# A change to a kernel

A Trainium2 kernel in raw Bass. Each change is traced through the code before it is run; then its result is given, and at the end why.

## The inputs

From the reference program:

~~~python
D_MODEL = 1024
BATCH = 1
SEQ = 256
DEPTH = 2
N_A_LAYERS = (DEPTH + 1) // 2
N_B_LAYERS = DEPTH - N_A_LAYERS
HEAD_DIM = 64
N_HEADS = D_MODEL // HEAD_DIM
N_KV = 4
GQA_R = N_HEADS // N_KV
KV_DIM = N_KV * HEAD_DIM
NUM_BUCKETS = 32
MAX_DISTANCE = 2048
CMP_BLOCK = 32
CMP_STRIDE = 16
CMP_HIDDEN = 256
SEL_BLOCK = 64
SEL_TOPN = 8
SEL_Q_CHUNK = 16
FORCE_BONUS = 100.0
WIN = 256
BAND_BLOCK = 128
DILATIONS = ((128, 1), (512, 4), (2048, 16))
N_DIL = len(DILATIONS)
FFN_HIDDEN = -(-8 * D_MODEL // (3 * 256)) * 256
RMS_EPS = 1e-6
NEG_INF = -1e30
A_IN_DIM = D_MODEL + 6 * KV_DIM + 3 * N_HEADS
B_Q_DIM = N_DIL * D_MODEL
SHARED_KV_DIM = N_DIL * 2 * KV_DIM
DEPTH_2 = 1
CHUNK = 64
Q_BLOCK = 128
A_HEADS = 8
A_HEAD_DIM = 64
A_WIDTH = A_HEADS * A_HEAD_DIM
IDX_HEADS = 4
IDX_DIM = 64
TOPK_MAX = 256
REL_BUCKETS = 32
REL_MAX_DIST = 128
SSM_GROUPS = 16
SSM_GROUP_CH = 16
SSM_WIDTH = SSM_GROUPS * SSM_GROUP_CH
SSM_STATE = 64
DT_MIN = 0.001
DT_MAX = 0.1
MEM_TOKENS = 256
def setup_inputs(seed=0):
    out = dict(first_inputs(seed))
    for name, value in second_inputs(seed + 1).items():
        if name != "x":
            out[name + "_2"] = value
    return out
def setup_inputs(seed=0):
    import zlib
    import numpy as np
    out = dict(_drawn_inputs(seed))
    spreads = {}
    factors = {'a_b_gate': 2.858,
     'a_pe_k': 4.849,
     'kv_norm': 2.996,
     'ffn1_norm_2': 4.311,
     'mix_norm_2': 3.569,
     'a_q_gain_2': 8.0,
     'a_k_gain_2': 8.0,
     'ssm_lambda_re_2': 64.0,
     'ssm_lambda_im_2': 27.008,
     'ssm_log_dt_2': 29.76,
     'ssm_b_re_2': 38.496,
     'ssm_b_im_2': 37.824,
     'ssm_c_re_2': 39.936,
     'ssm_c_im_2': 36.856,
     'mem_norm_2': 8.0,
     'm_q_gain_2': 8.0,
     'm_k_gain_2': 8.0,
     'ffn2_norm_2': 7.12,
     'final_norm_2': 7.801,
     'rel_bias_2': 3.456}
    for name, (base, spread) in spreads.items():
        noise = np.random.default_rng([zlib.crc32(name.encode()), seed]).standard_normal(out[name].shape)
        drawn = base * np.exp(spread * noise) if base else spread * noise
        out[name] = __import__('jax').numpy.asarray(drawn.astype(out[name].dtype))
    for name, factor in factors.items():
        out[name] = (out[name] * factor).astype(out[name].dtype)
    return out
~~~

## The kernel

This version passes the check below. Parts that the changes do not touch are left out, as marked.

~~~python
from contextlib import ExitStack
import math
import numpy as np
import concourse.bass as bass
from concourse import mybir
F32 = mybir.dt.float32
F32R = mybir.dt.float32r
ALU = mybir.AluOpType
ACT = mybir.ActivationFunctionType
AX_X = mybir.AxisListType.X
class Names:
    pass
P = 128
D = 1024
S = 256
TT = S // P
KT = D // P
# ... lines 18 to 20 left out
HEADS = 16
# ... lines 22 to 64 left out
def slot(n):
    return n % 3
# ... lines 67 to 112 left out
def load_unit(sp, m, n, parts):
    if n >= 3:
        sp.wait_ge(m.lo_done, n - 2)
    assert len(parts) == UNITS[n][1], (n, UNITS[n])
    for dst, src in parts:
        sp.dma_start(dst, src).then_inc(m.raw_landed[slot(n)], 16)
def split_hi(act, m, n):
# ... lines 120 to 124 left out
    act.activation(hi, raw, ACT.Copy).then_inc(m.hi_done, 1)
def split_lo(dve, m, n):
    w = UNITS[n][2]
    dve.wait_ge(m.hi_done, n + 1)
    hi, lo, raw = split_views(m, n, w)
    dve.tensor_tensor(lo, raw, hi.bitcast(F32), ALU.subtract).then_inc(m.lo_done, 1)
# ... lines 131 to 142 left out
def upper_rows(pe, out, rows_hi, wh, wl, start, stationary=True):
    for x, w in enumerate((wh, wl)):
        ins = pe.matmul(out, *((rows_hi, w) if stationary else (w, rows_hi)), start=start and x == 0, stop=False,
                        skip_group_check=True)
    return ins
def lower_rows(pe, out, rows_lo, wh, stationary=True):
    return pe.matmul(out, *((rows_lo, wh) if stationary else (wh, rows_lo)), start=False, stop=True,
                     skip_group_check=True)
def mm(pe, out, lhsT, rhs, start, stop=True):
    return pe.matmul(out, lhsT, rhs, start=start, stop=stop, skip_group_check=True)
ROW_NORMS = {0: (0, 0), 2: (1, 4), 5: (2, 12), 6: (3, 16)}
def norm_bank(m, k, b):
    return m.pb[{5: (0, 1, 3, 2), 6: (4, 5, 6, 7)}.get(k, (0, 1, 2, 3))[b]]
def norm_squares_scalar(act, m, k, src, junk, ready, tiles=range(TT)):
    sem, value, per_tile = ready
# ... lines 158 to 184 left out
    src = norm_bank(m, k, b)[:, (kt % 2) * S:(kt % 2 + 1) * S]
    return (turned_round(row), parities(src)) if (k, g) == (2, 1) else (row, src)
def norm_turned_scalar(act, m, k, g, outs, second=0, gains=False):
    if gains:
        act.wait_ge(m.s("gains_set"), 1)
    for b in range(4):
        act.wait_ge(m.s("norm_transposed"), 4 * ROW_NORMS[k][0] + b + 1)
        if second:
            act.wait_ge(m.s("norm_lo"), ROW_NORMS[k][1] + b + 1)
# ... lines 194 to 196 left out
        ins.then_inc(m.s("norm_hi"), 1)
# ... lines 198 to 207 left out
def norm_scale_vector(dve, m, k, src, out, t):
    dve.wait_ge(m.s("norm_root"), TT * ROW_NORMS[k][0] + t + 1)
# ... lines 210 to 213 left out
def norm_turned_vector(dve, m, k, g, outs, second=0):
    for b in range(4):
        dve.wait_ge(m.s("norm_hi"), ROW_NORMS[k][1] + second + b + 1)
# ... lines 217 to 221 left out
        ins.then_inc(m.s("norm_lo"), 1)
def norm_tensor(pe, m, k, src, tiles=range(TT), banks=range(4)):
# ... lines 224 to 239 left out
def wait_rows(pe, m, k, half):
    pe.wait_ge(m.s("norm_lo"), ROW_NORMS[k][1] + 2 * half + 2)
# ... lines 242 to 258 left out
    rows = tile_rows(m, r)
# ... lines 260 to 266 left out
        ins = pe.transpose(tile_bank(m, t, kt), rows[:, t, kt * P:(kt + 1) * P], m.IDENT[:, :])
        if kt % 2 == 1:
            ins.then_inc(m.s("tile_turned"), 1)
def tile_hi_scalar(act, m, r, t, kts=range(KT)):
    g = FFN_GAIN[r]
    for kt in kts:
        act.wait_ge(m.s("tile_turned"), 8 * r + 4 * t + kt // 2 + 1)
        ins = act.activation(m.HTH[:, kt, t * P:(t + 1) * P], tile_bank(m, t, kt), ACT.Copy,
                             scale=m.GC[:, g * KT + kt:g * KT + kt + 1])
# ... lines 276 to 312 left out
def tile_scales_gpsimd(pool, m, r, factor):
    step, ready = m.s("tile_root"), m.s("tile_scale")
# ... lines 315 to 334 left out
    pool.tensor_scalar(m.RH[:, :], q, 0.5 * math.sqrt(D), None, ALU.mult).then_inc(ready, 1)
    pool.tensor_tensor(m.RF[:, :], q, q, ALU.mult).then_inc(ready, 1)
    pool.wait_ge(ready, 3 * r + 2)
    pool.tensor_scalar(m.RF[:, :], m.RF[:, :], factor * D, None, ALU.mult).then_inc(ready, 1)
# ... lines 339 to 360 left out
def ffn_sync(sp, m, r, w_up, w_down):
# ... lines 362 to 367 left out
        at = bass.ds(s * FSTEP, FSTEP)
# ... lines 369 to 375 left out
    with sp.Fori(0, NSTEP - 2) as s:
        for j, parts in ((4, down_parts(n0 + 4, s)), (5, up_parts(n0 + 5, 0, s + 2)),
                         (6, up_parts(n0 + 6, 1, s + 2))):
            sp.wait_ge(m.lo_done, n0 + j - 2 + 3 * s)
# ... lines 380 to 385 left out
def turned(tiles, s):
    k = 2 if s is LAST else 0
    return tiles[:, k:k + 2, :].rearrange("p k t -> p (k t)")
def ffn_scalar(act, m, r):
    n0, f0 = first_unit(f"ffn{r}"), r * NSTEP
    up_done, th, tr, hi = (m.s(f"ffn_{x}") for x in ("up0", "tanh", "transposed", "hi"))
    def split(j, s):
# ... lines 393 to 395 left out
        act.activation(m.WH[:, slot(n0 + j), :], m.RAW[:, slot(n0 + j), :], ACT.Copy).then_inc(m.hi_done, 1)
    def gate(s, n):
        act.wait_ge(up_done, s + 1 + f0)
        act.activation(m.TH[:, 0, :], m.pb[0][:, 0:FSTEP], ACT.Tanh, scale=m.RH[:, 0:1]).then_inc(th, 1)
        act.wait_ge(m.unit_used, n)
        act.activation(m.TH[:, 1, :], m.pb[1][:, 0:FSTEP], ACT.Tanh, scale=m.RH[:, 1:2]).then_inc(th, 1)
    def turned_hi(s):
        act.wait_ge(tr, s + 1 + f0)
        act.activation(turned(m.OTH, s), m.pb[TR_BANK][:, :], ACT.Copy).then_inc(hi, 1)
# ... lines 405 to 430 left out
def ffn_vector(dve, m, r):
    n0, f0 = first_unit(f"ffn{r}"), r * NSTEP
    th, hi, lo, u, g = (m.s(f"ffn_{x}") for x in ("tanh", "hi", "lo", "silu", "gated"))
    def split(j, s):
        dve.wait_ge(m.hi_done, n0 + j + 1 + 3 * s)
        dve.tensor_tensor(m.WL[:, slot(n0 + j), :], m.RAW[:, slot(n0 + j), :],
                          m.WH[:, slot(n0 + j), :].bitcast(F32), ALU.subtract).then_inc(m.lo_done, 1)
# ... lines 438 to 470 left out
def ffn_tensor(pe, m, r, following=None):
    n0, f0 = first_unit(f"ffn{r}"), r * NSTEP
    up_done, g, tr, lo = (m.s(f"ffn_{x}") for x in ("up0", "gated", "transposed", "lo"))
    def up_half(s, j, e, half, first=False, free=None):
        pe.wait_ge(m.lo_done, n0 + j + half + 1 + e)
        sl = slot(n0 + j + half)
        for t in range(TT):
            if free is not None:
# ... lines 479 to 482 left out
            if first and half == 0:
                for k in range(4):
                    pe.wait_ge(m.s("tile_hi"), 8 * r + 4 * t + k // 2 + 1)
                    col = slice(k * 512, (k + 1) * 512)
                    upper_rows(pe, m.pb[t][:, :], m.HTH[:, k, tok], m.WH[:, sl, col], m.WL[:, sl, col], k == 0)
            for k in range(4):
# ... lines 489 to 492 left out
                if first and half == 0:
                    ins = lower_rows(pe, m.pb[t][:, :], m.HTL[:, k, tok], m.WH[:, sl, col])
                else:
                    ins = mm3(pe, m.pb[t][:, :], m.HTH[:, kt, tok], m.HTL[:, kt, tok],
                              m.WH[:, sl, col], m.WL[:, sl, col], kt == 0)
# ... lines 498 to 510 left out
    def down(s, j, e, start, tiles=range(TT)):
        sl = slot(n0 + j)
        gth, gtl = turned(m.OTH, s), turned(m.OTL, s)
        for t in tiles:
            if t == 0:
                pe.wait_ge(m.lo_done, n0 + j + 1 + e)
                pe.wait_ge(lo, s + 1 + f0)
            order = [(q, h) for q in range(2) for h in range(2)]
            if s is LAST and t == 1:
                order = [(q, h) for h in range(2) for q in range(2)]
            for q, h in order:
                if s is LAST and t == 1 and q == 1 and h == 1 and following is not None:
# ... lines 523 to 525 left out
                ins = mm3(pe, m.pb[DOWN_BANK + 2 * t + h][:, :], gth[:, tok], gtl[:, tok],
                          m.WH[:, sl, col], m.WL[:, sl, col], start and q == 0)
                if s is LAST and (t, q, h) in ((0, 1, 1), (1, 1, 0)):
# ... lines 529 to 551 left out
def residual_half(dve, m, factor, t, h):
    x = m.XR[:, t, h * 512:(h + 1) * 512]
    dve.scalar_tensor_tensor(out=x, in0=m.pb[DOWN_BANK + 2 * t + h][:, :],
                             scalar=1.0 if factor is None else factor[:, t:t + 1], in1=x, op0=ALU.mult, op1=ALU.add)\
# ... lines 556 to 585 left out
    for n, src in enumerate([i["a_q_gain_2"], i["a_k_gain_2"], i["m_q_gain_2"], i["m_k_gain_2"]]):
        for h in range(2):
            loads.append((m.HG[h * DH:(h + 1) * DH, n:n + 1], src.rearrange("a d -> d a")))
    for n, src in enumerate([i["a_pe_k"], i["a_pe_v"]]):
# ... lines 590 to 593 left out
        for n, src in enumerate([i["a_w2_k"], i["a_w2_v"]]):
# ... lines 595 to 597 left out
    for dst, src in loads:
        pool.dma_start(dst, src).then_inc(m.consts_in, 16)
def first_loads_scalar(act, m):
    i = m.i
    act.dma_start(m.IDENT[:, :], i["c_ident"]).then_inc(m.s("ident_in"), 16)
    act.dma_start(m.HOT, i["c_hot"]).then_inc(m.s("table_inputs_in"), 16)
# ... lines 604 to 607 left out
    for src, n in gains:
        rows = src.rearrange("(k p) -> k p", p=P) if len(src.shape) == 1 else src.rearrange("g (k p) -> (g k) p", p=P)
        act.dma_start(m.GROW[g * KT:(g + n) * KT, :], rows).then_inc(m.s("gains_in"), 16)
        g += n
def first_loads_gpsimd(pool, m):
    i = m.i
    pool.wait_ge(m.s("mask_row_set"), 1)
    pool.dma_start(m.RB[0:32, :], i["rel_bias"]).then_inc(m.s("table_rows_in"), 16)
# ... lines 616 to 619 left out
    for dst, src in ((m.A.W1K, i["a_w1_k"]), (m.A.W1V, i["a_w1_v"])):
        act.dma_start(dst, src[0].rearrange("(u p) n -> p u n", p=P)).then_inc(m.s("w1_in"), 16)
def setup_vector(dve, m):
    dve.memset(m.RB[:, :], NEG).then_inc(m.s("mask_row_set"), 1)
    dve.memset(m.NEGHALF[:, 0:2], -0.5).then_inc(m.s("neghalf_set"), 1)
    dve.memset(m.NEGHALF[:, 2:3], -1.0).then_inc(m.s("neghalf_set"), 1)
def gain_columns_vector(dve, m):
    dve.wait_ge(m.s("gains_turned"), 1)
    dve.tensor_copy(m.GC[:, :], m.pb[7][:, 0:72]).then_inc(m.s("gains_set"), 1)
def gain_columns_tensor(pe, m):
    pe.wait_ge(m.s("gains_in"), 16 * N_GAINS)
    pe.transpose(m.pb[7][:, 0:72], m.GROW[:, :], m.IDENT[0:72, 0:72]).then_inc(m.s("gains_turned"), 1)
def tables_tensor(pe, m, parts):
    w = W_ALL // 3
    if 0 in parts:
        pe.wait_ge(m.s("table_inputs_in"), 16)
        pe.wait_ge(m.s("table_rows_in"), 48)
    for c in parts:
        if c == 3:
            pe.wait_ge(m.s("gains_set"), 1)
            ins = mm(pe, m.pb[7][0:8, 0:W_IDX], m.RBI[:, :], m.HOTI, True)
        else:
            ins = mm(pe, m.pb[4 + c][0:HEADS, 0:w], m.RB[:, :], m.HOT[:, c * w:(c + 1) * w], True)
    ins.then_inc(m.s("tables_made"), 1)
def sliding(table, start, step, dims):
# ... lines 645 to 651 stand in the diff
            .then_inc(m.s("tables_copied"), 1)
    act.activation(m.TAB8, m.pb[7][0:8, 0:W_IDX], ACT.Copy).then_inc(m.s("tables_copied"), 1)
def class_blocks(c):
    return ((0, O_ODD + c * W_FOUR, 2), (2, O_WIDE, 2), (4, O_EVEN + c * W_FOUR, 2), (6, O_ODD + (c + 1) * W_FOUR, 2))
def tables_gpsimd(pool, m):
    pool.wait_ge(m.s("tables_copied"), 4)
    for copy in range(2):
        pool.dma_start(m.TD[copy], m.TAB16[:, O_NAT:O_NAT + W_NAT]).then_inc(m.s("tables_stored"), 16)
        pool.dma_start(m.TDI[copy], m.TAB8).then_inc(m.s("tables_stored"), 16)
    for c in range(2):
        for block, at, n in class_blocks(c):
            pool.dma_start(m.TDB[:, c, block:block + n, :], m.TAB16[:, at:at + n * W_FOUR])\
                .then_inc(m.s("tables_stored"), 16)
def bias_a_gpsimd(pool, m, heads):
    pool.wait_ge(m.s("tables_stored"), 16 * 12)
    for h in heads:
        pool.dma_start(m.BIAS[:, h, :], sliding(m.TD, h * W_NAT + O_NAT + 127, 1, [[1, S]]))\
            .then_inc(m.s("bias_a_in"), 16)
def project_turned(pe, m, n, bank, tiles, src, norm=None, between=None):
    for half in range(2):
        if half == 1 and between is not None:
            between()
        project_turned_part(pe, m, n, bank, tiles, src, norm, half)
def project_turned_part(pe, m, n, bank, tiles, src, norm, half):
    if norm is not None:
        wait_rows(pe, m, norm, half)
    pe.wait_ge(m.lo_done, n + half + 1)
    sl = slot(n + half)
    for i, sel in enumerate(tiles):
        for k in range(4):
            kt = 4 * half + k
            wh, wl = sel(m.WH[:, sl, :], k), sel(m.WL[:, sl, :], k)
            ins = mm3(pe, m.pb[bank + i // 2][:, (i % 2) * S:(i % 2 + 1) * S], wh, wl,
                      src[0][:, kt, :], src[1][:, kt, :], kt == 0 and i % 2 == 0)
    ins.then_inc(m.unit_used, 1)
# ... lines 687 to 706 left out
def project_keys_a_part(pe, m, n, bank, half, k):
    if k == 0:
        pe.wait_ge(m.lo_done, n + half + 1)
    sl, kt = slot(n + half), 4 * half + k
    for i in range(2):
        at = slice(k * 512 + i * P, k * 512 + (i + 1) * P)
        mm3(pe, m.pb[bank][:, i * S:(i + 1) * S], m.WH[:, sl, at], m.WL[:, sl, at], m.HTH[:, kt, :], m.HTL[:, kt, :],
            kt == 0 and i == 0)
    at = slice(k * 512 + S, (k + 1) * 512)
    for t in range(TT):
        tok = slice(t * P, (t + 1) * P)
        ins = mm3(pe, m.pb[bank + 1][:, t * S:(t + 1) * S], m.HTH[:, kt, tok], m.HTL[:, kt, tok], m.WH[:, sl, at],
                  m.WL[:, sl, at], kt == 0 and t == 0)
    if k == 3:
        ins.then_inc(m.unit_used, 1)
def project_last_keys_a_tensor(pe, m, n, bank):
    pe.wait_ge(m.lo_done, n + 1)
    for k in range(4):
        for i in range(2):
            at = slice(k * 512 + i * P, k * 512 + (i + 1) * P)
            ins = mm3(pe, m.pb[bank][:, i * S:(i + 1) * S], m.WH[:, slot(n), at], m.WL[:, slot(n), at],
                      m.HTH[:, 4 + k, :], m.HTL[:, 4 + k, :], False)
    ins.then_inc(m.s("a_products_made"), 1)
def project_last_values_a_tensor(pe, m, n, bank):
    for k in range(4):
        at = slice(k * 512 + S, (k + 1) * 512)
        for t in range(TT):
            tok = slice(t * P, (t + 1) * P)
            ins = mm3(pe, m.pb[bank][:, t * S:(t + 1) * S], m.HTH[:, 4 + k, tok], m.HTL[:, 4 + k, tok],
                      m.WH[:, slot(n), at], m.WL[:, slot(n), at], False)
    ins.then_inc(m.unit_used, 1)
def project_gate_a_tensor(pe, m, n):
    pe.wait_ge(m.lo_done, n + 1)
    for kt in range(KT):
        at = slice(kt * 48, (kt + 1) * 48)
        ins = mm3(pe, m.pb[7][0:48, 0:S], m.WH[:, slot(n), at], m.WL[:, slot(n), at], m.HTH[:, kt, :],
                  m.HTL[:, kt, :], kt == 0)
    ins.then_inc(m.unit_used, 1)
def turn_gate_a_tensor(pe, m):
    pe.wait_ge(m.s("gate_steps"), 2)
    for t in range(TT):
# ... lines 748 to 759 stand in the diff
    pe.wait_ge(m.s("a_right_out"), 1)
    project_turned(pe, m, n + 4, 0, [cols(j * P) for j in range(4)], src)
    pe.wait_ge(m.s("a_left_out"), 2)
    pe.wait_ge(m.s("a_right_out"), 2)
    project_keys_a_tensor(pe, m, n + 6, 2)
    pe.wait_ge(m.s("tables_copied"), 4)
    compress_hidden_tensor(pe, m)
    project_gate_a_tensor(pe, m, n + 8)
    pe.wait_ge(m.s("a_left_out"), 4)
    pe.wait_ge(m.s("a_right_out"), 4)
    score_pair_a_tensor(pe, m, 0)
# ... lines 771 to 781 left out
    score_pair_a_tensor(pe, m, 1)
    project_last_values_a_tensor(pe, m, n + 10, 5)
    compress_turn_tensor(pe, m)
def project_a_scalar(act, m):
    n = first_unit("a_in")
    evac = m.s("a_left_out")
    def left(b):
        return m.pb[b][:, :].rearrange("p (r t) -> p r t", r=2)
    split_hi(act, m, n + 3)
    split_hi(act, m, n + 4)
    act.wait_ge(m.unit_used, n + 2)
    act.activation(m.A.QT[:, 0, 0:2, :], left(0), ACT.Copy, scale=0.125).then_inc(evac, 1)
    split_hi(act, m, n + 5)
    split_hi(act, m, n + 6)
    act.wait_ge(m.unit_used, n + 4)
    act.activation(m.A.QT[:, 1, 0:2, :], left(2), ACT.Copy, scale=0.125).then_inc(evac, 1)
    split_hi(act, m, n + 7)
    act.wait_ge(m.unit_used, n + 6)
    copy_shifted(act, m, m.A.KC2, m.pb[0], True).then_inc(evac, 1)
    split_hi(act, m, n + 8)
    split_hi(act, m, n + 9)
    act.wait_ge(m.unit_used, n + 8)
    act.activation(m.A.KST, left(2), ACT.Copy).then_inc(evac, 1)
# ... lines 805 to 808 left out
    act.activation(m.A.GT[0:48, :], m.pb[7][0:48, 0:S], ACT.Tanh, bias=m.BGATE[0:48, :], scale=0.5)\
# ... lines 810 to 817 left out
    act.activation(m.A.KWT, left(4), ACT.Copy).then_inc(evac, 1)
    compress_turned_scalar(act, m)
def copy_shifted(eng, m, dst, bank, on_act):
    src = bank[:, :].rearrange("p (g t) -> p g t", g=2)
    for par in range(2):
        rows = src[par * DH:(par + 1) * DH]
        for h in range(2):
            out = dst[h * DH:(h + 1) * DH, par::2, 0:S - h]
            if on_act:
                ins = eng.activation(out, rows[:, :, h:S], ACT.Copy)
            else:
                ins = eng.tensor_copy(out, rows[:, :, h:S])
    return ins
def project_a_vector(dve, m):
    n = first_unit("a_in")
    evac = m.s("a_right_out")
    def right(b):
        return m.pb[b][:, :].rearrange("p (r t) -> p r t", r=2)
    for j in range(2, 5):
        split_lo(dve, m, n + j)
    dve.wait_ge(m.unit_used, n + 2)
    dve.tensor_scalar(m.A.QT[:, 0, 2:4, :], right(1), 0.125, None, ALU.mult).then_inc(evac, 1)
    split_lo(dve, m, n + 5)
    split_lo(dve, m, n + 6)
    dve.wait_ge(m.unit_used, n + 4)
    dve.tensor_scalar(m.A.QT[:, 1, 2:4, :], right(3), 0.125, None, ALU.mult).then_inc(evac, 1)
    split_lo(dve, m, n + 7)
    dve.wait_ge(m.consts_in, 16 * m.n_consts)
    dve.tensor_scalar(m.BGATE[0:48, :], m.BGATE[0:48, :], 0.5, None, ALU.mult).then_inc(m.s("gate_steps"), 1)
    dve.wait_ge(m.unit_used, n + 6)
    copy_shifted(dve, m, m.A.VC2, m.pb[1], False).then_inc(evac, 1)
    split_lo(dve, m, n + 8)
    split_lo(dve, m, n + 9)
    dve.wait_ge(m.unit_used, n + 8)
    dve.tensor_copy(m.A.VS, right(3)).then_inc(evac, 1)
# ... lines 853 to 864 left out
    dve.tensor_copy(m.A.VW, right(5)).then_inc(evac, 1)
def compress_gpsimd(pool, m):
    pool.wait_ge(m.consts_in, 16 * m.n_consts)
    pool.wait_ge(m.s("a_left_out"), 3)
    pool.wait_ge(m.s("a_right_out"), 3)
    for n, (dst, src) in enumerate(((m.A.RK, m.A.KC2), (m.A.RV, m.A.VC2))):
# ... lines 871 to 882 left out
    bias_a_gpsimd(pool, m, range(15, HEADS))
def compress_hidden_tensor(pe, m):
    pe.wait_ge(m.s("w1_in"), 32)
    pe.wait_ge(m.s("blocks_ready"), 2)
    for u in range(16):
        for n, (w1, r) in enumerate(((m.A.W1K, m.A.RK), (m.A.W1V, m.A.RV))):
            ins = mm(pe, m.pb[4][n * DH:(n + 1) * DH, 0:S], r[:, u, :, :].rearrange("p g n -> p (g n)"), w1[:, u, :],
# ... lines 890 to 894 left out
        ins = pe.transpose(m.pb[6][:, S + k * P:S + (k + 1) * P], m.A.GX[:, k * P:(k + 1) * P], m.IDENT[:, :])
    ins.then_inc(m.s("a_products_made"), 1)
def compress_keys_tensor(pe, m):
    pe.wait_ge(m.s("hidden_copied"), 1)
    pe.wait_ge(m.consts_in, 16 * m.n_consts)
    for k in range(2):
        ins = mm(pe, m.pb[6][:, 0:DH], m.W2[:, 0, k, :], m.A.GH[:, k, 0, :], k == 0, k == 1)
    ins.then_inc(m.s("k_cmp_made"), 1)
def compress_scores_tensor(pe, m, t):
    pe.wait_ge(m.s("k_cmp_ready"), 1)
    for T in range(8):
        G, r = T // 4, T % 4
        out = m.pb[2 + t][:, 0:256].rearrange("p (g r n) -> p g r n", g=4, r=4)[:, 2 * G:2 * G + 2, r, :]
        ins = mm(pe, out, m.A.QT[:, G, r, t * P:(t + 1) * P], m.A.KCB[:, G, :, :], T == 0)
    ins.then_inc(m.s("cmp_scored"), 1)
def compress_values_tensor(pe, m):
    pe.wait_ge(m.s("v_hidden_spread"), 1)
    for g in range(KV):
        for k in range(2):
            lhs = m.A.HID[:, k, g, :].rearrange("p r n -> p (r n)")
            ins = mm(pe, m.pb[6][:, S + g * DH:S + (g + 1) * DH], lhs, m.W2[:, 1, k, 0:DH], g == 0 and k == 0,
# ... lines 916 to 926 left out
def gelu_vector(dve, m, tag, x, y, src, out):
    d = m.s(f"{tag}_steps")
    if src is not None:
# ... lines 930 to 940 left out
def gelu_scalar(act, m, tag, y):
    act.wait_ge(m.s(f"{tag}_steps"), 4)
    act.activation(y, y, ACT.Tanh, scale=math.sqrt(2 / math.pi)).then_inc(m.s(f"{tag}_tanh"), 1)
def compress_keys_scalar(act, m):
    act.wait_ge(m.s("k_cmp_made"), 1)
    act.wait_ge(m.s("padding_zero"), 1)
    src = m.pb[6][:, 0:DH].rearrange("p (g n) -> p g n", g=KV)
    for par in range(2):
        rows = slice(par * DH, (par + 1) * DH)
        ins = act.activation(m.A.KCB[rows, :, par, 0:NCMP], src[rows, par::2, 0:NCMP], ACT.Copy)
# ... lines 951 to 955 left out
def compress_values_scalar(act, m):
    act.wait_ge(m.s("v_cmp_made"), 1)
    act.activation(m.A.VCR, m.pb[6][:, S:2 * S].rearrange("p (g d) -> p g d", g=KV), ACT.Copy)\
        .then_inc(m.s("v_cmp_ready"), 1)
def compress_turned_scalar(act, m):
    for t in range(TT):
        act.wait_ge(m.s("cmp_turned"), t + 1)
        act.activation(m.A.PCT[:, :, t * P:(t + 1) * P],
                       m.pb[6 + t][:, :].rearrange("p (g q) -> p g q", g=KV), ACT.Copy)\
# ... lines 965 to 975 left out
        src = m.A.GH[:, k, 1, :].rearrange("p (g n) -> p g n", g=KV)[:, :, 0:NCMP]
        ins = dve.tensor_copy(m.A.HID[:, k, :, :, 0:NCMP], src.unsqueeze(2).to_broadcast([P, KV, 4, NCMP]))
    ins.then_inc(m.s("v_hidden_spread"), 1)
def compress_weights_vector(dve, m):
    d = m.s("cmp_steps")
    dve.wait_ge(m.s("bias_a_in"), 16 * HEADS)
# ... lines 982 to 989 left out
    def each(col):
        return col.unsqueeze(2).to_broadcast([P, TT * HEADS, NCMP])
# ... lines 992 to 1021 left out
def score_pair_a_tensor(pe, m, p):
# ... lines 1023 to 1027 left out
    for q, (a, b, tok) in enumerate(HALVES_A):
        for par in range(2):
            rows = slice(par * DH, (par + 1) * DH)
            kt = (m.A.KST, m.A.KWT)[br][rows, G, 0:b - a]
            ins = mm(pe, m.pb[2 * (p % 2) + par][:, a:b], m.A.QT[rows, G, r, tok * P:(tok + 1) * P], kt, q == 0)
            if q == 1:
                ins.then_inc(m.s("a_scored"), 1)
def attend_a_tensor(pe, m):
    pe.wait_ge(m.s("a_left_out"), 5)
    for p in range(2, NPA + SUM_AFTER):
        if p < NPA:
            score_pair_a_tensor(pe, m, p)
        if p == 2:
            pe.wait_ge(m.s("a_right_out"), 5)
# ... lines 1042 to 1052 left out
        if p >= SUM_AFTER:
# ... lines 1054 to 1058 left out
            if br == 0:
# ... lines 1060 to 1062 left out
                for par in range(2):
                    g = 2 * G + par
                    pe.matmul(out[par * DH:(par + 1) * DH, 0:S], m.A.VCR[rr, g, :], m.A.PCT[rr, g, :], start=True,
                              stop=False, skip_group_check=True, tile_position=(32 * r, par * DH))
            pe.wait_ge(m.s("a_turned_copied"), 2 * (i + 1))
            v = (m.A.VS, m.A.VW)[br]
            for keys, (a, b) in enumerate(((0, S), (P, S))):
                for par in range(2):
                    g = 2 * G + par
                    pt = m.A.PT[:, i % 2, par, keys * S:keys * S + b - a]
                    ins = mm(pe, out[par * DH:(par + 1) * DH, a:b], v[:, keys, g * DH:(g + 1) * DH], pt, False,
# ... lines 1074 to 1076 left out
def bias_pair_a_vector(dve, m, p):
    T, G, r, br = pair_a(p)
    for par in range(2):
# ... lines 1080 to 1083 left out
        for a, b, tok in HALVES_A:
            c = 0 if tok == 1 else P
            dve.tensor_tensor_reduce(out=m.A.PB[:, p % RING_PAIRS, par, a:b],
                                     in0=m.pb[2 * (p % 2) + par][:, a:b], in1=m.BIAS[:, h, c:c + b - a],
                                     scale=-1.0, scalar=3e38, op0=ALU.add, op1=ALU.min,
# ... lines 1089 to 1121 left out
def exp_pair_a_scalar(act, m, p):
    for par in range(2):
        for x, (a, b, tok) in enumerate(HALVES_A):
            act.wait_ge(m.s("a_biased"), 4 * p + 2 * par + x + 1)
            w = m.A.PB[:, p % RING_PAIRS, par, a:b]
            act.activation(w, w, ACT.Exp, bias=m.A.NM[:, p, par, tok:tok + 1], scale=-1.0,
                           accum_out=m.A.RS[:, p, par, tok:tok + 1]).then_inc(m.s("a_exp"), 1)
def attend_a_scalar(act, m):
    def out_hi(T):
        act.wait_ge(m.s("a_summed"), 2 * (LAST_PAIR[T] + 1))
        act.activation(m.OTH[:, T, :], m.pb[6 + T % 2][:, 0:S], ACT.Copy).then_inc(m.s("a_out_hi"), 1)
# ... lines 1133 to 1147 left out
def out_sync(sp, m, stage, w):
    n = first_unit(stage)
    rows = w.rearrange("(g a r d) n -> g a d r n", g=2, a=2, r=4)
    for c in range(2):
        for G in range(2):
            if stage == "a_out" and n == first_unit(stage) + 1:
                sp.wait_ge(m.s("bias_a_in"), 16 * HEADS)
# ... lines 1155 to 1158 left out
def out_tensor(pe, m, stage, src, ready, following):
    n = first_unit(stage)
    for c in range(2):
        for G in range(2):
            pe.wait_ge(m.lo_done, n + 1)
            for t in range(TT):
                if c == 0:
                    pe.wait_ge(ready, 8 if G else (4, 7)[t])
# ... lines 1167 to 1188 left out
def project_kv_tensor(pe, m, n, bank, norm=None, between=None):
    for half in range(2):
        if half == 1 and between is not None:
            between()
        pe.wait_ge(m.lo_done, n + half + 1)
        sl = slot(n + half)
# ... lines 1195 to 1207 left out
def project_kv_first(pe, m, n, bank, norm, half):
    sl, base = slot(n + half), ROW_NORMS[norm][1]
    for part, ready in enumerate(("norm_hi", "norm_lo")):
        for k in range(4):
            kt = 4 * half + k
            pe.wait_ge(m.s(ready), base + kt // 2 + 1)
# ... lines 1214 to 1228 left out
def project_b_tensor(pe, m):
    n = first_unit("b_in")
    for c in range(9):
        bank = 4 + 2 * (c % 2)
# ... lines 1233 to 1235 left out
        if c == 3:
            pe.wait_ge(m.s("norm_lo"), ROW_NORMS[2][1] + 8)
# ... lines 1238 to 1247 left out
def project_b_scalar(act, m):
    n = first_unit("b_in")
    evac = m.s("b_left_out")
# ... lines 1251 to 1253 left out
    for c in range(9):
# ... lines 1255 to 1263 left out
        bank = m.pb[4 + 2 * (c % 2)]
        src = bank[:, :].rearrange("p (i s) -> p i s", i=2)
        if c < 3:
            act.activation(m.B.KT[:, c, :, :], src, ACT.Copy).then_inc(evac, 1)
        else:
            g, G = QUERIES_B[c - 3]
            act.activation(m.B.QT[:, g, G, 0:2, :], src, ACT.Copy, scale=0.125).then_inc(evac, 1)
def out_b(bank):
    return classes(bank[:, 0:S])[:, :, ::-1, ::-1].rearrange("p a c i -> p i c a")
def project_b_vector(dve, m):
    n = first_unit("b_in")
    evac = m.s("b_right_out")
# ... lines 1276 to 1278 left out
    for c in range(9):
# ... lines 1280 to 1289 left out
        bank = m.pb[5 + 2 * (c % 2)]
        rows = bank[:, :].rearrange("p (t d) -> p t d", t=TT)
        if c == 0:
            dve.tensor_copy(m.B.V, rows).then_inc(evac, 1)
        elif c < 3:
# ... lines 1295 to 1297 left out
            ins.then_inc(evac, 1)
        else:
            g, G = QUERIES_B[c - 3]
            dve.tensor_scalar(m.B.QT[:, g, G, 2:4, :], rows, 0.125, None, ALU.mult).then_inc(evac, 1)
# ... lines 1302 to 1327 left out
        rows = slice(par * DH, (par + 1) * DH)
# ... lines 1329 to 1332 left out
        at = FOUR_BLOCK[a] * P + (g - 1) * DH
# ... lines 1334 to 1362 left out
        q, at = a * P + half * DH, FOUR_BLOCK[a] * P + half * DH
# ... lines 1364 to 1433 left out
def attend_b_scalar(act, m):
    for q in range(1, NQB + 2):
# ... lines 1436 to 1441 left out
        if q >= 2:
# ... lines 1443 to 1445 left out
            act.activation(out_view(m.OTH[:, T, :], bank), bank, ACT.Copy).then_inc(m.s("b_out_hi"), 1)
        if q <= NQB:
            turned_pair_b_scalar(act, m, 2 * q - 1)
def final_gains_gpsimd(pool, m, k, ready, gain):
    pool.wait_ge(*ready)
# ... lines 1451 to 1499 left out
    at = HEAD_COLS[tag][0]
# ... lines 1501 to 1503 left out
        ins = dve.tensor_tensor(out.rearrange("p (h d) -> p h d", d=DH), raw.rearrange("p (h d) -> p h d", d=DH), f,
                                ALU.mult)
# ... lines 1506 to 1513 left out
def turned_heads_scalar(act, m, n, out, bank, gain):
    act.wait_ge(m.s("head_turned"), n)
    act.activation(out, bank, ACT.Copy, scale=gain).then_inc(m.s("head_copied"), 1)
# ... lines 1517 to 1523 left out
def project_rows_half(pe, m, n, half, banks, src):
    pe.wait_ge(m.lo_done, n + half + 1)
    sl = slot(n + half)
# ... lines 1527 to 1547 left out
def memory_scalar(act, m):
    n = first_unit("mem_kv")
    act.wait_ge(m.unit_used, n + 2)
    act.wait_ge(m.s("norm_transposed"), 4 * (ROW_NORMS[6][0] + 1))
    for t in range(TT):
        ins = act.activation(m.C.SQMK[:, t * S:(t + 1) * S], m.pb[t][:, 0:S], ACT.Square)
# ... lines 1554 to 1557 left out
        ins = dve.tensor_copy(m.C.MV[:, t, :], m.pb[t][:, S:2 * S])
# ... lines 1559 to 1581 left out
    src = (m.OTH, m.OTL)
# ... lines 1583 to 1632 left out
def project_inner_half(pe, m, n, half):
    wait_rows(pe, m, 6, half)
    pe.wait_ge(m.lo_done, n + half + 1)
    sl = slot(n + half)
# ... lines 1637 to 1642 left out
        at = slice(k * 512 + S, (k + 1) * 512)
# ... lines 1644 to 1648 left out
def project_turned_half(pe, m, n, half, bank):
    pe.wait_ge(m.lo_done, n + half + 1)
    sl = slot(n + half)
# ... lines 1652 to 1660 left out
    for x, src in enumerate((m.C.KVT, m.C.KWT)):
# ... lines 1662 to 1667 left out
        ins = pe.transpose(m.pb[5][:, t * P:(t + 1) * P], m.C.KN[:, t, :], m.IDENT[:, :])
    ins.then_inc(m.s("head_turned"), 1)
def inner_c_scalar(act, m):
# ... lines 1671 to 1684 left out
        ins = act.activation(C.SQQ[:, t * 512:(t + 1) * 512], m.pb[t][:, :], ACT.Square)
# ... lines 1686 to 1690 left out
    act.activation(C.KWT, m.pb[3][:, S:2 * S], ACT.Copy).then_inc(ev, 1)
# ... lines 1692 to 1694 left out
        ins = act.activation(C.KI[h * DH:(h + 1) * DH, :], m.pb[3][0:DH, S:2 * S], ACT.Copy)
# ... lines 1696 to 1717 left out
def key_rows_scalar(act, m):
    C = m.C
    act.wait_ge(m.s("head_turned"), 4)
    rows = m.pb[5][:, :].rearrange("p (x t c) -> p x t c", x=2, t=TT)
    act.activation(C.VA, rows[:, 0, :, DH:P], ACT.Copy)
    act.activation(C.WI, rows[:, 1, :, DH:DH + 4], ACT.Copy, scale=0.0625).then_inc(m.s("c_evacuated"), 1)
    for t in range(TT):
        ins = act.activation(C.KSQ[:, t, :], rows[:, 0, t, 0:DH], ACT.Square, accum_out=C.HSS[:, 32 + t:33 + t])
    ins.then_inc(m.s("head_squared"), 1)
def key_scale_scalar(act, m):
    C = m.C
    act.wait_ge(m.s("head_factor"), 2 * HEAD_NORMS["k"] + 2)
    for t in range(TT):
        for h in range(2):
            ins = act.activation(C.KN[:, t, h * DH:(h + 1) * DH], m.pb[5][:, t * P:t * P + DH], ACT.Copy,
                                 scale=C.HF[:, 32 + t:33 + t])
# ... lines 1734 to 1782 left out
def index_tensor(pe, m, h):
# ... lines 1784 to 1787 left out
    rows = slice((h % 2) * DH, (h % 2 + 1) * DH)
    q, k = m.C.QI[rows, h // 2, :], m.C.KI[rows, :]
    bank = m.pb[2 + h % 2]
    mm(pe, bank[:, 0:S], q[:, P:S], k, True)
    mm(pe, bank[:, S:S + P], q[:, 0:P], k[:, 0:P], False).then_inc(m.s("i_scored"), 1)
# ... lines 1793 to 1932 left out
def bias_c_vector(dve, m, j):
# ... lines 1934 to 1937 left out
    for q, (a, b) in enumerate(halves_c(j)):
# ... lines 1939 to 1941 left out
        dve.tensor_tensor_reduce(out=m.C.PB[:, j % RINGP, a:b], in0=m.pb[SCORE_BANK + j % 2][:, a:b], in1=bias,
                                 scale=-1.0, scalar=3e38, op0=ALU.add, op1=ALU.min,
# ... lines 1944 to 2025 left out
def weigh_c_scalar(act, m, i):
    act.wait_ge(m.s("c_factor"), i + 1)
    act.wait_ge(m.s("c_exp"), 2 * (i + 1))
    for q, (a, b) in enumerate(halves_c(i)):
        w = m.C.PB[:, i % RINGP, a:b]
        act.activation(w, w, ACT.Copy, scale=m.C.RD[:, i, q:q + 1]).then_inc(m.s("c_weighted"), 1)
# ... lines 2032 to 2095 left out
def state_loads_gpsimd(pool, m, ready):
    C, i = m.C, m.i
    pool.wait_ge(*ready)
# ... lines 2099 to 2108 left out
    for dst, src in loads:
# ... lines 2110 to 2129 left out
    for part in (TWO_PI_1, TWO_PI_2, TWO_PI_3):
# ... lines 2131 to 2219 left out
    rows = slice(32 * (j % 4), 32 * (j % 4) + 32)
    u = m.C.UT[rows, j // 4, :]
    for n in range(2):
        ins = pe.matmul(m.pb[6 + j % 2][:, n * S:(n + 1) * S], m.C.BT[rows, n, j // 4, :], u, start=n == 0,
                        stop=True, skip_group_check=True, tile_position=(32 * (j % 4), 0))
    ins.then_inc(m.s("s5_inputs"), 1)
def state_output_tensor(pe, m, i):
    pe.wait_ge(m.s("s5_states"), 2 * (i + 1))
    at = slice(32 * (i % 4), 32 * (i % 4) + 32)
    out = m.pb[4][at, (i // 4) * S:(i // 4 + 1) * S]
    for n in range(2):
        ins = pe.matmul(out, m.C.CT[:, n, i // 4, at], m.C.XS[:, i % 2, n, :], start=i < 4 and n == 0, stop=n == 1,
                        skip_group_check=True, tile_position=(0, 32 * (i % 4)))
# ... lines 2233 to 2255 left out
        ins = dve.scalar_tensor_tensor(out=C.Y[:, jj, :], in0=C.UT[:, jj, :], scalar=C.DCOL[:, jj:jj + 1],
                                       in1=m.pb[4][:, jj * S:(jj + 1) * S], op0=ALU.mult, op1=ALU.add)
# ... lines 2258 to 2262 left out
def state_scalar(act, m):
    gelu_scalar(act, m, "s5g", m.C.YT)
    act.wait_ge(m.s("s5g_steps"), 6)
    act.activation(m.HTH[:, 4:6, :], m.C.Y, ACT.Copy).then_inc(m.s("s5_hi"), 1)
# ... lines 2267 to 2301 left out
        at = first_gate + b * D + c * 512
# ... lines 2303 to 2322 left out
def glu_tensor(pe, m, c, t):
    n = branch_unit(1, c)
    pe.wait_ge(m.lo_done, n + 1)
# ... lines 2326 to 2337 left out
def memory_out_tensor(pe, m, c):
    n = branch_unit(2, c)
    pe.wait_ge(m.s("c_out_lo"), 2)
    pe.wait_ge(m.lo_done, n + 1)
# ... lines 2342 to 2352 left out
def chosen_out_tensor(pe, m, k, c):
    n = branch_unit(0, c)
    pe.wait_ge(m.s("c_out_lo"), 3 + k)
    if k == 0:
        pe.wait_ge(m.s("m_read"), 7 + c)
        pe.wait_ge(m.s("c_biased"), 2 * (NC - 1 + c))
        pe.wait_ge(m.lo_done, n + 1)
    for t in range(TT):
        ins = chosen_out_part(pe, m, k, c, t)
    return ins
def chosen_out_part(pe, m, k, c, t):
    n, tok, at = branch_unit(0, c), slice(t * P, (t + 1) * P), slice(k * 512, (k + 1) * 512)
# ... lines 2365 to 2376 left out
        ins = pe.transpose(m.pb[m_view(t, half)][:, k * P:(k + 1) * P], m.C.MM[:, t, kt * P:(kt + 1) * P],
                           m.IDENT[:, :])
    ins.then_inc(m.s("m_turned"), 1)
def mixer_left_upper(pe, m, G, t):
    n, tok = first_unit("c_out") + G, slice(t * P, (t + 1) * P)
    pe.wait_ge(m.s("m_hi"), 2 * G + t + 1)
    pe.wait_ge(m.lo_done, n + 1)
    for r in range(4):
        k, at = 4 * G + r, slice(r * 512, (r + 1) * 512)
# ... lines 2386 to 2391 left out
        k, at = 4 * G + r, slice(r * 512, (r + 1) * 512)
        ins = lower_rows(pe, m.pb[DOWN_BANK + 2 * t][:, :], m.OTL[:, k, tok], m.WH[:, slot(n), at])
    if t == 1:
        ins.then_inc(m.unit_used, 1)
def mixer_out_tensor(pe, m):
# ... lines 2397 to 2407 left out
    for G in range(2):
        pe.wait_ge(m.lo_done, n + 2 + G + 1)
# ... lines 2410 to 2420 left out
        k, at = 4 * G + r, slice(r * 512, (r + 1) * 512)
        ins = mm3(pe, m.pb[DOWN_BANK + 2 * t + c][:, :], m.OTH[:, k, tok], m.OTL[:, k, tok], m.WH[:, slot(n), at],
                  m.WL[:, slot(n), at], k == 0)
# ... lines 2424 to 2431 left out
    at = (slice(None), slice(4 * half, 4 * half + 4), slice(t * P, (t + 1) * P))
# ... lines 2433 to 2435 left out
def glu_scalar(act, m, c, t):
# ... lines 2437 to 2439 left out
    act.activation(m.C.TB, m.pb[1][:, :], ACT.Tanh, scale=0.5).then_inc(m.s("m_tanh_glu"), 1)
# ... lines 2441 to 2493 left out
        self.base, self.at = base, at
# ... lines 2495 to 2503 left out
def views(ctx, nc, m):
# ... lines 2505 to 2507 left out
    m.HN = sb("rows", [P, TT, D])
    m.HTH, m.HTL = sb("turned_hi", [P, KT, S], F32R), sb("turned_lo", [P, KT, S], F32R)
    m.OTH, m.OTL = sb("second_hi", [P, KT, S], F32R), sb("second_lo", [P, KT, S], F32R)
    m.RAW = sb("raw_units", [P, 3, ULEN])
    m.WH, m.WL = sb("units_hi", [P, 3, ULEN], F32R), sb("units_lo", [P, 3, ULEN], F32R)
# ... lines 2513 to 2518 left out
    rows = m.HN[:, :, :].rearrange("p t d -> p (t d)")
# ... lines 2520 to 2531 left out
    m.HOT, m.TAB16, m.HOTI, m.TAB8 = m.HOT_[0:33], m.TAB16_[0:HEADS], m.HOTI_[0:32], m.TAB8_[0:8]
    m.RB, m.RBI, m.GROW = m.RB_[0:33], m.RBI_[0:32], m.GROW_[0:72]
# ... lines 2534 to 2539 left out
    m.A = A = Names()
    cut = Cutter(arena, 0)
    A.QT = cut.take(2, 4, S)
    A.KC2 = cut.take(KV, S)
    A.VC2 = cut.take(KV, S)
    A.KST = cut.take(2, S)
    A.KWT = cut.take(2, S)
    A.VS = cut.take(TT, S)
    A.VW = cut.take(TT, S)
    A.GATE = cut.take(TT, 48)
    A.KCB = cut.take(2, 2, 16)
    A.VCR = cut.take(KV, DH)
    A.SC = cut.take(TT, HEADS, 16)
    A.CM = cut.take(TT, HEADS)
    A.CD = cut.take(TT, HEADS)
    A.GX = A.VCR.rearrange("p g d -> p (g d)")
    A.GY = cut.take(S)
# ... lines 2557 to 2581 left out
    B.QT = cut.take(3, 2, 4, S)
# ... lines 2583 to 2628 left out
    C.QT = cut.take(2, 2 * S)
# ... lines 2630 to 2682 left out
def hybrid_transformer_kernel(nc, i, out):
    with ExitStack() as ctx:
# ... lines 2685 to 2688 left out
        m.TD = nc.dram_tensor("distance_tables", [2, HEADS, W_NAT], F32, kind="Internal").ap()
        m.TDB = nc.dram_tensor("class_distance_tables", [HEADS, 2, 8, W_FOUR], F32, kind="Internal").ap()
        m.TDI = nc.dram_tensor("index_distance_table", [2, 8, W_IDX], F32, kind="Internal").ap()
        sems = {}
        def semaphore(name):
# ... lines 2694 to 2700 left out
        m.hi_done, m.lo_done, m.unit_used = (semaphore(x) for x in ("hi_done", "lo_done", "unit_used"))
# ... lines 2702 to 2704 left out
        HT, OT = (m.HTH, m.HTL), (m.OTH, m.OTL)
# ... lines 2706 to 2845 left out
            split_ahead(dve, m, split_lo, "c_out", 2, 4)
            out_left_residual(dve, m, "c_out")
            tile_vector(dve, m, 3, lambda t: out_residual(dve, m, "c_out", t))
            ffn_vector(dve, m, 3)
            final_norm_vector(dve, m)
        @block.tensor
        def _(pe):
            pe.wait_ge(m.s("ident_in"), 16)
# ... lines 2854 to 2860 stand in the diff
            ffn_tensor(pe, m, 0)
            norm_tensor(pe, m, 2, m.HN)
            project_b_tensor(pe, m)
            attend_b_tensor(pe, m)
            out_tensor(pe, m, "b_out", OT, m.s("b_out_lo"), 1)
            ffn_tensor(pe, m, 1, 2)
            ffn_tensor(pe, m, 2)
# ... lines 2868 to 2899 left out
~~~

## The check

Each version is built for the chip and then run in the instruction-level simulator with its race detector on. The run must end, and the outputs must be finite and agree with the reference within bounds. A version can fail by a data race, a semaphore race, a deadlock, NaN or inf, wrong values, a read of memory that it has not written, or a refusal by the build. The simulator fills memory that was never written with NaN and refuses most reads of bytes that still belong to an earlier tile.

## Change 1, to the kernel above

~~~diff
--- before.py
+++ after.py
@@ -645,7 +645,7 @@
     size = table.shape[1] * table.shape[2]
     return bass.AP(table.tensor, start, [[size - step * DH, 2], [-step, DH]] + dims)
 def tables_scalar(act, m):
-    act.wait_ge(m.s("tables_made"), 2)
+    act.wait_ge(m.s("tables_made"), 1)
     w = W_ALL // 3
     for c in range(3):
         act.activation(m.TAB16[:, c * w:(c + 1) * w], m.pb[4 + c][0:HEADS, 0:w], ACT.Copy)\
@@ -748,12 +748,28 @@
         ins = pe.transpose(m.pb[7][:, S + t * 48:S + (t + 1) * 48], m.A.GT[0:48, t * P:(t + 1) * P],
                            m.IDENT[0:48, 0:48])
     ins.then_inc(m.s("gate_steps"), 1)
+def project_first_a_tensor(pe, m, n):
+    sl = slot(n)
+    def part(w, rows, ready, start, stop):
+        for k in range(4):
+            if ready is not None:
+                pe.wait_ge(m.s(ready), ROW_NORMS[0][1] + k // 2 + 1)
+            for i in range(4):
+                at = slice(i * 512 + k * P, i * 512 + (k + 1) * P)
+                ins = pe.matmul(m.pb[i // 2][:, (i % 2) * S:(i % 2 + 1) * S], w[:, sl, at], rows[:, k, :],
+                                start=start and k == 0 and i % 2 == 0, stop=stop, skip_group_check=True)
+        return ins
+    pe.wait_ge(m.hi_done, n + 1)
+    part(m.WH, m.HTH, "norm_hi", True, False)
+    pe.wait_ge(m.lo_done, n + 1)
+    part(m.WL, m.HTH, None, False, False)
+    part(m.WH, m.HTL, "norm_lo", False, True).then_inc(m.unit_used, 1)
 def project_a_tensor(pe, m):
     n = first_unit("a_in")
     src = (m.HTH, m.HTL)
     heads = [head_pair(r) for r in range(4)]
-    project_turned_part(pe, m, n, 0, heads, src, 0, 0)
-    tables_tensor(pe, m, (2, 3))
+    project_first_a_tensor(pe, m, n)
+    tables_tensor(pe, m, range(4))
     project_turned_part(pe, m, n, 0, heads, src, 0, 1)
     project_turned(pe, m, n + 2, 2, heads, src)
     pe.wait_ge(m.s("a_left_out"), 1)
@@ -2854,7 +2870,6 @@
             norm_tensor(pe, m, 0, m.HN, (0,))
             gain_columns_tensor(pe, m)
             norm_tensor(pe, m, 0, m.HN, (1,))
-            tables_tensor(pe, m, (0, 1))
             project_a_tensor(pe, m)
             attend_a_tensor(pe, m)
             out_tensor(pe, m, "a_out", OT, m.s("a_out_lo"), 0)
~~~

### Trace

**Step 1. Inventory, in diff order.**
- `tables_scalar`: the wait on `tables_made` drops from 2 to 1. It guards ScalarE reads of `pb[4]` to `pb[7]`.
- New `project_first_a_tensor`: three passes over unit n (`WH`×`HTH`, `WL`×`HTH`, `WH`×`HTL`). It writes `pb[0]` and `pb[1]`, waits on `hi_done`, `norm_hi`, `lo_done` and `norm_lo`, and adds 1 to `unit_used`.
- `project_a_tensor`: the half 0 call of `project_turned_part` is replaced, and `tables_tensor` gets `range(4)`.
- Tensor block: `tables_tensor(pe, m, (0, 1))` is removed.

**Step 2. Count of `tables_made`.** `tables_tensor` increments once per call, after its loop, on the last `ins`. Two calls gave 2; one call over 0, 1, 2, 3 gives 1, attached to the c = 3 matmul. Does that one increment cover c = 0 to 2? The Trainium skill's TensorE page says matmuls complete in program order, so it does. The new threshold of 1 therefore matches.

**Step 3. Waits in the tables call.** `if 0 in parts` still holds for `range(4)`, so the waits `table_inputs_in` 16 and `table_rows_in` 48 are kept. At c = 3, `gains_set` ≥ 1 comes before the write of `pb[7][0:8, ...]`, after VectorE has read `pb[7][:, 0:72]`. Each bank 4 to 7 gets its own start flag. The first half's output is in banks 0 and 1, so no accumulator is touched. Tables 0 and 1 now come later, yet ScalarE already needed parts 2 and 3, which stood behind the first half. No new cycle shows here.

**Step 4. Waits removed with the old first half.** The old call was `project_turned_part(pe, m, n, 0, heads, src, 0, 0)`. With norm = 0 and half = 0 it ran `wait_rows`, that is `pe.wait_ge(m.s("norm_lo"), ROW_NORMS[k][1] + 2 * half + 2)`, or `norm_lo` ≥ 2, then `lo_done` ≥ n + 1. Only then did it write `pb[0]` and `pb[1]`. The new code replaces this with `hi_done` ≥ n + 1 and, at k = 0, `norm_hi` ≥ 0 + 0 + 1 = 1.

**Step 5. What banks 0 and 1 hold at that moment.** `norm_bank` uses `{5: ..., 6: ...}.get(k, (0, 1, 2, 3))[b]`, so norm 0 puts its transposed rows in banks 0 to 3. The source is `norm_bank(m, k, b)[:, (kt % 2) * S:(kt % 2 + 1) * S]`: bank 0 holds kt 0 and 1, and bank 1 holds kt 2 and 3. In `norm_turned_scalar`, each b waits for `norm_transposed`, produces the high rows and adds one to `norm_hi`. In `norm_turned_vector`, each b waits `norm_hi` ≥ b + 1, produces the low rows and adds one to `norm_lo`. The body of the vector step is left out; a low residual of the row needs the unrounded value as well as the high part, and the helper returns `(row, src)` for it.

**Step 6. First trip of the new loop, pass 1, k = 0.** PE passes at `norm_hi` = 1.
- i = 0 and 1 write `m.pb[0][:, 0:256]` and `[:, 256:512]`, i = 0 with start set.
- i = 2 and 3 write both halves of `m.pb[1]`, i = 2 with start set.

Is `pb[1]` already read by ScalarE? That read is the step ending in `norm_hi` = 2, and at k = 0 and 1 PE asks only for 1. The wait for 2 comes at k = 2, after eight matmuls have written the two banks. Is `pb[0]` already read by VectorE? VectorE begins its b = 0 residual at the same `norm_hi` = 1 that releases PE, and the read is confirmed only by `norm_lo` = 1, which PE awaits only in pass 3.

**Step 7. Can another wait close this?** `hi_done` ≥ n + 1 comes from ScalarE's `split_hi`. Its place against `norm_turned_scalar` in the scalar block is left out. If it came after all four norm steps, ScalarE's own reads would be covered. VectorE's would not: no printed ScalarE wait for norm 0's high rows depends on `norm_lo`, because `if second:` is false with the default second = 0. `lo_done` ≥ n + 1 comes only after pass 1 has finished its 16 matmuls. Earlier `norm_tensor` waits cannot await consumers of transposes it has only just issued. So the VectorE reads of banks 0 and 1 remain unordered with PE's writes.

The Trainium skill's PSUM page says that a TensorE write and a VectorE or ScalarE access to one bank and quadrant at the same time collide, even at different addresses. Here the same bytes are also overwritten, so low rows could become the projection minus the high row.

**Step 8. Middle and last trips.** At k = 2 and 3 PE waits `norm_hi` ≥ 2 and again writes both banks, while `norm_lo` may still be 0 or 1. Pass 3 waits `norm_lo` ≥ 1, then 2, so `HTL` is ordered before it is read, but the overwrite has already happened. `HTH` tiles 0 to 3 are covered by `norm_hi` 1 and 2. No deadlock arises, because every awaited producer can advance without this function.

**Step 9. Accumulation and counts.** Start is set only in pass 1 at k = 0 for i = 0 and 2, once per bank, and that clears the whole bank before the second column half is written. i = 1 and 3 find the bits clear and overwrite. Passes 2 and 3 accumulate, and `unit_used` rises once, as before. The arithmetic holds when taken alone.

**Step 10. Weight columns.** The new slice is `i * 512 + k * P`, where the old one went through `head_pair(r)`. That selector and the unit's load are left out, so agreement cannot be decided.

**Step 11. Weighing.** The tables change closes by count and in-order matmul completion. The early start does not: replacing `norm_lo` ≥ 2 with `norm_hi` ≥ 1 removes the only printed guard on reuse of norm 0's banks 0 and 1. The missing order exists on every schedule, and a race detector would meet it before any comparison of values. The forecast is a data race in PSUM between PE's first projection and VectorE's (possibly also ScalarE's) reads of the transposed rows.

Verdict before the run: it fails with a data race (chance of passing: 5 in 100).

### Result

The version failed with a data race.

~~~text
PsumBankConflict: PSUM bank conflict (core 0): PE WRITE(bank0) and the earlier DVE READ(bank0) both use PSUM bank 0, partitions 0-31, and nothing orders them: the earlier instruction is DVE instruction #11 and engine PE is only synchronized with DVE instructions through #8.
Prior Instruction I-2601 : DVE TensorScalarPtr out=[dt.float32r@turned_lo_set+256:[[2048, 128], [1, 256]]] in=[dt.float32@bank0_set+256:[[512, 128], [1, 256]], dt.float32@gain_cols_set+1:[[72, 128], [1, 1]], dt.float32@turned_hi_set+256:[[2048, 128], [1, 256]]] op0=AluOpType.mult reverse0=False op1=AluOpType.subtract reverse1=False apply_transpose=False is_tensor_scalar_addr=False is_scalar_tensor_tensor=True is_tensor_tensor_scan=False negate_second_output=False  update:S[norm_lo]++1
Current Instruction I-4398 :  PE Matmult wait:S[norm_hi]>=1 out=[dt.float32@bank0_set:[[512, 128], [1, 256]]] in=[dt.float32r@turned_hi_set:[[2048, 128], [1, 256]], dt.float32r@units_hi_set:[[6144, 128], [1, 128]]] start_tensor_calc=True stop_tensor_calc=False tile_size=(128, 128) tile_position=(0, 0) 
~~~

## Trying a fix

Steps 6 and 7 found it. I-4398 is pass 1's first matmul, released by `norm_hi` ≥ 1. I-2601 is DVE instruction #11, still reading bank0 from column 256 before incrementing `norm_lo`. PE is ordered only through DVE #8. Bank 1 has the same gap.

~~~diff
--- before.py
+++ after.py
@@ -752,11 +752,14 @@
     sl = slot(n)
     def part(w, rows, ready, start, stop):
-        for k in range(4):
-            if ready is not None:
-                pe.wait_ge(m.s(ready), ROW_NORMS[0][1] + k // 2 + 1)
-            for i in range(4):
-                at = slice(i * 512 + k * P, i * 512 + (k + 1) * P)
-                ins = pe.matmul(m.pb[i // 2][:, (i % 2) * S:(i % 2 + 1) * S], w[:, sl, at], rows[:, k, :],
-                                start=start and k == 0 and i % 2 == 0, stop=stop, skip_group_check=True)
+        for b in range(2):
+            if start:
+                pe.wait_ge(m.s("norm_lo"), ROW_NORMS[0][1] + b + 1)
+            for k in range(4):
+                if ready is not None:
+                    pe.wait_ge(m.s(ready), ROW_NORMS[0][1] + k // 2 + 1)
+                for i in (2 * b, 2 * b + 1):
+                    ins = pe.matmul(m.pb[b][:, (i % 2) * S:(i % 2 + 1) * S], head_pair(i)(w[:, sl, :], k),
+                                    rows[:, k, :], start=start and k == 0 and i % 2 == 0, stop=stop,
+                                    skip_group_check=True)
         return ins
     pe.wait_ge(m.hi_done, n + 1)
~~~

Pass 1 now fills bank 0 after `norm_lo` 1 and bank 1 after `norm_lo` 2, so each bank's VectorE reads precede its overwrite, and the `norm_hi` waits cover ScalarE. The order by high part, the early `hi_done` start and the single tables call stay. Start flags and `unit_used` keep their counts. Using `head_pair` removes the doubt of step 10 about columns. A left-out wait on `tables_made` or an unseen bank user remains the main risk. Chance of passing: 85 in 100.

The patched version passed the check.

The pass bears out the missing order: bank 0 is written after `norm_lo` 1 and bank 1 after `norm_lo` 2. The patched version was not run on a chip. This cures the fault and keeps the high-part order and the single tables call. It gives up the start on `norm_hi` alone, so pass 3's `norm_lo` waits are already met. The `head_pair` swap was not tested alone, so the run leaves the slice unjudged.

## Why change 1 failed

A wait for an operand does not free the output bank unless it also covers the bank's readers. The old first half waited `norm_lo` ≥ 2 through `wait_rows` before it touched `m.pb[0]` and `m.pb[1]`, which protected both the low rows and the banks they were made from.

A chip could meet this fault too (not run): the Trainium skill's PSUM page makes a TensorE write beside a VectorE read in one bank and quadrant a collision error with wrong data, whatever the columns. The overwrite could also spoil the low rows.

The trace in hindsight. Steps 4 to 7 decided it, and the missing order they name holds. Step 7's formula for a spoiled low row, the projection minus the high row, leaves out a factor: I-2601 multiplies what it reads from the bank by a gain column before it subtracts the high row. The recount agrees: eight matmuls before `norm_hi` ≥ 2 is asked, 16 in pass 1, one `tables_made` increment. The result settles that `hi_done` does not order the VectorE read of bank 0. Whether ScalarE's read of bank 1 was also unordered in the failing version stays open, since the place of `split_hi` is left out; in the patched version `norm_lo` ≥ 2 covers it. Step 10's weight columns stay open for the slice as written, because the patched version selects them with `head_pair`.

To carry over. When a matmul is started earlier by swapping a wait on the last consumer for one on an earlier producer, check who still reads the output bank as well as whether the operands are ready; the dropped wait may have guarded both.
